# A change to a kernel

A Trainium2 kernel in Tile. Each change is traced through the code before it is run; then its result is given, and at the end why.

## The inputs

From the reference program:

~~~python
D_MODEL = 1024
BATCH = 1
SEQ = 512
DEPTH = 2
N_META = 16
NORM_EPS = 1e-6
CHUNK = 128
CONV_K = 4
N_BRANCH = 4
RWKV_WIDTH = D_MODEL
RWKV_HEAD = 64
RWKV_HEADS = RWKV_WIDTH // RWKV_HEAD
RWKV_W_RANK = 64
RWKV_A_RANK = 64
RWKV_G_RANK = 128
RWKV_V_RANK = 32
RWKV_LN_EPS = 64e-5
SSM_WIDTH = D_MODEL
SSM_HEAD = 64
SSM_HEADS = SSM_WIDTH // SSM_HEAD
SSM_GROUPS = 4
SSM_STATE = 128
RET_HEADS = 8
RET_QK_WIDTH = D_MODEL // 2
RET_V_WIDTH = D_MODEL
RET_QK_HEAD = RET_QK_WIDTH // RET_HEADS
RET_V_HEAD = RET_V_WIDTH // RET_HEADS
ROPE_BASE = 10000.0
LRU_WIDTH = D_MODEL
LRU_BLOCKS = 8
LRU_BLOCK = LRU_WIDTH // LRU_BLOCKS
LRU_C = 8.0
FFN_HIDDEN = -(-8 * D_MODEL // (3 * 256)) * 256
RWKV_SIZES = (RWKV_WIDTH, RWKV_WIDTH, RWKV_WIDTH, RWKV_W_RANK, RWKV_A_RANK, RWKV_G_RANK)
SSM_XBC = SSM_WIDTH + 2 * SSM_GROUPS * SSM_STATE
SSM_SIZES = (SSM_WIDTH, SSM_XBC, SSM_HEADS)
RET_SIZES = (RET_QK_WIDTH, RET_QK_WIDTH, RET_V_WIDTH, RET_V_WIDTH)
~~~

The reference program's inputs, by name, type and shape:

~~~text
x: float32 [1, 512, 1024]
meta: float32 [16, 1024]
norm_mix: float32 [2, 1024]
norm_ffn: float32 [2, 1024]
w_in: float32 [2, 1024, 15632]
rwkv_mu: float32 [2, 3328]
rwkv_w2: float32 [2, 64, 1024]
rwkv_a2: float32 [2, 64, 1024]
rwkv_g2: float32 [2, 128, 1024]
rwkv_vec: float32 [2, 6, 1024]
rwkv_rk: float32 [2, 16, 64]
rwkv_v0: float32 [1, 1024]
rwkv_v1: float32 [1, 1024, 32]
rwkv_v2: float32 [1, 32, 1024]
ssm_conv_w: float32 [2, 4, 2048]
ssm_conv_b: float32 [2, 2048]
ssm_dt_bias: float32 [2, 16]
ssm_a_log: float32 [2, 16]
ssm_d: float32 [2, 16]
ssm_norm: float32 [2, 1024]
lru_conv_w: float32 [2, 4, 1024]
lru_conv_b: float32 [2, 1024]
lru_w_gate: float32 [2, 2, 8, 128, 128]
lru_b_gate: float32 [2, 2, 1024]
lru_lambda: float32 [2, 1024]
w_branch: float32 [2, 4, 1024, 1024]
w_out: float32 [2, 1024, 1024]
w_ffn_in: float32 [2, 1024, 5632]
w_ffn_out: float32 [2, 2816, 1024]
final_norm: float32 [1024]
~~~

## The kernel

This version passes the check below. Parts that the changes do not touch are left out, as marked.

~~~python
import math
from contextlib import ExitStack
import numpy as np
import concourse.bacc as bacc
import concourse.bass as bass
import concourse.tile as tile
from concourse import mybir
from concourse.bass_utils import run_bass_kernel_spmd
F32 = mybir.dt.float32
F32R = mybir.dt.float32r
AF = mybir.ActivationFunctionType
ALU = mybir.AluOpType
PSUM = bass.MemoryType.PSUM
MUL, ADD, SUB, MIN, MAX = ALU.mult, ALU.add, ALU.subtract, ALU.min, ALU.max
DEPTH = 2
D = 1024
NT = 8
T = 528
H2 = 264
META = 16
FH = 2816
NF = FH // 128
C64 = 9
PAD = 48
TP = T + PAD
CL = 88
NC = 6
RWKV0, SSM0, RET0, LRU0, GATE0 = 0, 3328, 6416, 9488, 11536
PCOLS = [
# ... lines 30 to 33 left out
POFF, NPAR = {}, 0
# ... lines 35 to 37 left out
CCOLS = [("ident", 128), ("ones", 128), ("hb", 128), ("cent", 128), ("tri", 128), ("cau", 88),
         ("qdec", 4 * 88), ("kdec", 4 * 88), ("cdec", 4), ("cos", T), ("sin", T)]
COFF, NCST = {}, 0
# ... lines 41 to 43 left out
SOON = 1000
DENSE = 5.4
OTHERS = 8 * (2 * DENSE + 2.6) + DENSE + 4 * (6 * DENSE + 10.4) + 4 * (6 * DENSE + 14.3)
F1, F2, F3 = 48.0, 33.0, 170.0
UV = 2
GK = 2, 3, 3
NCST0 = COFF["qdec"]
def _constants():
    c = np.zeros((128, NCST), np.float32)
    def put(name, a):
        a = np.asarray(a)
        c[: a.shape[0], COFF[name]:COFF[name] + a.shape[1]] = a
# ... lines 56 to 73 left out
    put("cos", np.tile(np.cos(ang), (4, 1)))
    put("sin", np.tile(np.concatenate([-np.sin(ang), np.sin(ang)]), (2, 1)))
    return c
class _Em:
    def __init__(self, ctx, tc, io):
        self.ctx, self.tc, self.nc, self.io = ctx, tc, tc.nc, io
        self.reqs = []
        self.raws, self.nraw = [], 0
        self.wq = None
        self.dq = 0
    def pool(self, name, bufs, space=None, stack=None, side=None):
        kw = {} if space is None else {"space": space}
        if side:
            kw["side"] = side
        return (stack or self.ctx).enter_context(
            self.tc.tile_pool(name=name, bufs=bufs, reuse_waits="tile", **kw))
    def t(self, pool, cols, tag, bufs=None, dt=F32, parts=128):
        shape = [parts] + (list(cols) if isinstance(cols, (list, tuple)) else [cols])
        kw = {} if bufs is None else {"bufs": bufs}
        return pool.tile(shape, dt, tag=tag, name=tag, **kw)
    def soon(self):
        return self.tc.high_priority(offset=SOON)
# ... lines 96 to 111 left out
    def c(self, name, rows=slice(0, 128)):
        w = dict(CCOLS)[name]
        return self.cst[rows, COFF[name]:COFF[name] + w]
    def par(self, name, j=0, n=1, rows=slice(0, 128)):
        o = POFF[name] + j
        return self.pt[rows, o:o + n]
    def load_params(self, l):
        self.pt = self.t(self.cp, NPAR, "par")
        self.nc.sync.dma_start(out=self.pt, in_=self.io["par"][l])
# ... lines 121 to 130 left out
        def ts(out, in_, a, b):
            nc.vector.tensor_scalar(out=out, in0=in_, scalar1=a, scalar2=b, op0=MUL, op1=ADD)
# ... lines 133 to 166 left out
    def load_raw(self):
        raw = self.t(self.wp, [8, 128], "raw", bufs=3)
        self.nc.sync.dma_start(out=raw, in_=self.io["w"][self.nraw])
        self.nraw += 1
        self.raws.append(raw)
    def blocks8(self, reqs):
# ... lines 173 to 176 left out
        self.reqs.extend(reqs + [None] * (8 - len(reqs)))
        hi = self.t(self.wp, [8, 128], "whi", bufs=3, dt=F32R)
        lo = self.t(self.wp, [8, 128], "wlo", bufs=3, dt=F32R)
        n = len(reqs)
        with self.soon():
            nc.scalar.activation(hi[:, :n], raw[:, :n], AF.Copy)
            nc.vector.tensor_tensor(out=lo[:, :n], in0=raw[:, :n], in1=hi[:, :n].bitcast(F32), op=SUB)
        return hi, lo
    def wide(self, n=T):
        ps = self.t(self.psd, [2, 512], "d")
        return ps[:, :, :H2] if n == T else ps[:, 0:1, :n]
    def bank(self, pool):
        return self.t(pool, 512, "s")
    def dense(self, src, c0, X, nk=8, tok=0, n=T, ncol=128):
        nc = self.nc
        name, idx = src
        ps = self.wide(n)
        for k0 in range(0, nk, 8):
            ks = range(k0, min(nk, k0 + 8))
            hi, lo = self.blocks8([(name, idx, k * 128, c0, ncol) for k in ks])
            for k in ks:
                for w, xi in ((hi, 0), (hi, 1), (lo, 0)):
                    xv = v2(X[k][xi][:, tok:tok + n])
                    for h in range(xv.shape[1]):
                        nc.tensor.matmul(ps[:, h], w[:, k - k0], xv[:, h],
                                         start=(k == 0 and w is hi and xi == 0), stop=(k == nk - 1 and w is lo))
        return ps
    def dense_half(self, ws, X, nk, ts):
        ps = self.t(self.psd, [2, 512], "d")[:, 0, :ts.stop - ts.start]
        for k in range(nk):
            hi, lo = ws[k // 8]
            for w, xi in ((hi, 0), (hi, 1), (lo, 0)):
                self.nc.tensor.matmul(ps, w[:, k % 8], X[k][xi][:, ts],
                                      start=(k == 0 and w is hi and xi == 0), stop=(k == nk - 1 and w is lo))
        return ps
    def split(self, x, hpool, htag, ltag, bufs=None, n=T):
        nc = self.nc
        hi = self.t(hpool, T, htag, bufs=bufs, dt=F32R)[:, :n]
        lo = self.t(hpool, T, ltag, bufs=bufs, dt=F32R)[:, :n]
        nc.scalar.activation(hi, x, AF.Copy)
        nc.vector.tensor_tensor(out=lo, in0=x, in1=hi.bitcast(F32), op=SUB)
        return hi, lo
    def halves(self, pool, pairs, use, rows=128):
        n = pairs[0][1].shape[-1]
        w = H2 if n == T else n
        for o in range(0, n, w):
            ps = self.bank(pool)[:rows, :w]
            for i, (lhsT, rhs) in enumerate(pairs):
                self.nc.tensor.matmul(ps, lhsT, rhs[:, o:o + w], start=(i == 0), stop=(i == len(pairs) - 1))
            with self.soon():
                use(ps, slice(o, o + w))
    def norm_begin(self, wname, n):
        self.nw, self.nn, self.nacc = wname, n, None
        self.U = []
    def norm_add(self, j, s, split=True, eng=None):
# ... lines 232 to 234 left out
        if split:
            hi = self.t(self.hp, T, "hh", dt=F32R)[:, :n]
            lo = self.t(self.hp, T, "hl", dt=F32R)[:, :n]
            nc.scalar.activation(hi, s, AF.Copy, scale=self.par(self.nw, j))
            nc.vector.scalar_tensor_tensor(out=lo, in0=s, scalar=self.par(self.nw, j), in1=hi.bitcast(F32),
                                           op0=MUL, op1=SUB)
            self.U.append((hi, lo))
        sq = self.t(self.np, T, "nsq", bufs=3)[:, :n]
        nc.scalar.activation(sq, s, AF.Square)
# ... lines 244 to 246 left out
    def norm_end(self):
        r = self.nr = self.t(self.np, T, "nr")[:, :self.nn]
        with self.soon():
            self.halves(self.psm, [(self.c("ones"), self.nacc)], lambda ps, ts: self.nc.scalar.activation(
                r[:, ts], ps, AF.Ln, bias=self.bias[1e-6], scale=1.0 / D))
            self.nc.scalar.activation(r, r, AF.Exp, scale=-0.5)
    def normed(self, j, s):
        y = self.t(self.np, T, "nhn", bufs=2)[:, :self.nn]
        self.nc.vector.scalar_tensor_tensor(out=y, in0=s, scalar=self.par(self.nw, j), in1=self.nr, op0=MUL, op1=MUL)
        return y
    def conv(self, ps, p, tag, wcol, stride, bcol, j, bufs=None):
        nc = self.nc
        xc = self.t(p, T + 3, tag, bufs=bufs)
        nc.gpsimd.memset(xc[:, T:T + 3], 0.0)
        with self.soon():
            nc.scalar.activation(v2(xc[:, :T]), ps, AF.Identity, bias=self.par(bcol, j),
                                 scale=self.par(wcol, 3 * stride + j))
            for d in (1, 2, 3):
                nc.vector.scalar_tensor_tensor(out=v2(xc[:, d:d + T]), in0=ps,
                                               scalar=self.par(wcol, (3 - d) * stride + j),
                                               in1=v2(xc[:, d:d + T]), op0=MUL, op1=ADD)
        return xc[:, :T]
# ... lines 269 to 274 left out
        ps = self.dense(("w_in", l), LRU0 + j * 128, X)
# ... lines 276 to 308 left out
    def ret_consts(self, p):
        n = NCST - NCST0
        self.rc = self.t(p, n, "rc", bufs=1)
        self.nc.gpsimd.dma_start(out=self.rc, in_=self.io["cst"][:, NCST0:])
    def rcc(self, name, rows=slice(0, 128)):
        o, w = COFF[name] - NCST0, dict(CCOLS)[name]
        return self.rc[rows, o:o + w]
    def rope(self, ps, p, tag, dec, j):
# ... lines 317 to 328 left out
        nc.vector.tensor_tensor(
            out=r.rearrange("p (c x) -> p c x", c=NC), in0=x.rearrange("p (c x) -> p c x", c=NC),
            in1=self.rcc(dec)[:, j * CL:(j + 1) * CL].unsqueeze(1).broadcast_to([128, NC, CL]), op=MUL)
        return r
    def transposes(self, src, use):
        nc = self.nc
        k = src.shape[0]
        for a in range(2):
            ps = self.bank(self.psm)[:CL, :3 * k]
            for c in range(3):
                o = (3 * a + c) * CL
                nc.tensor.transpose(ps[:, c * k:c * k + k], src[:, o:o + CL], self.c("ident")[:k, :k])
            with self.soon():
                use(ps, a)
    def ret(self, l, j, X, p, out):
# ... lines 344 to 366 left out
        def halfview(t, a):
            return t[:, 3 * a:3 * a + 3].rearrange("p c x -> p (c x)")
        self.transposes(kr, lambda ps, a: nc.scalar.activation(halfview(kT, a), ps, AF.Copy))
        vTs, scs = [], []
        for e in range(2):
# ... lines 372 to 376 left out
            for a in range(2):
# ... lines 378 to 382 left out
                with self.soon():
                    nc.vector.tensor_tensor(
                        out=sc[:, a * H2:(a + 1) * H2].rearrange("p (c x) -> p c x", c=3),
                        in0=ps.rearrange("p (c x) -> p c x", c=3),
                        in1=self.c("cau", slice(0, CL)).unsqueeze(1).broadcast_to([CL, 3, CL]), op=MUL)
            scs.append(sc)
            yield 2.2
        R = self.t(p, [NC, 128], "R")
# ... lines 391 to 426 left out
    def group(self, fs, after=False):
        for i, f in enumerate(fs):
            ins = f()
            ins = getattr(ins, "ins", ins)
            if i or after:
                self.tc.add_manual_dep(
                    ins, self.glast.name,
                    mybir.DependencyInfo(mybir.DependencyClass.NoSync, mybir.DependencyReason.DATA),
                    reason="accumulation groups of one bank")
            self.glast = ins
    def ssm_common(self, l, X):
        with ExitStack() as st:
            yield from self._ssm_common(l, X, self.pool("dt", 1, stack=st), self.cp)
    def _ssm_common(self, l, X, p, keep):
        nc = self.nc
        ps = self.dense(("w_in", l), SSM0 + 3072, X, ncol=16)
# ... lines 443 to 460 left out
        self.een = self.t(keep, [16, NC], "een", bufs=1)
        nc.gpsimd.dma_start(out=self.een, in_=end.unsqueeze(0).broadcast_to([128, 16, NC]))
        pt = self.bank(self.psm)
        for i, a in enumerate((ac2, dt)):
# ... lines 465 to 478 left out
    def ssm_xbc(self, l, m, X, p, tag):
        nc = self.nc
        ps = self.dense(("w_in", l), SSM0 + 1024 + m * 128, X)
        xc = self.conv(ps, p, tag, "scw", 16, "scb", m)
        th = self.t(p, T, "M", bufs=3)
        nc.scalar.activation(th, xc, AF.Tanh, scale=0.5)
        nc.vector.scalar_tensor_tensor(out=xc, in0=th, scalar=1.0, in1=xc, op0=ADD, op1=MUL)
        return xc
    def ssm(self, l, g, X, p, out):
# ... lines 488 to 506 left out
        for a in range(2):
# ... lines 508 to 511 left out
            with self.soon():
                nc.vector.scalar_tensor_tensor(
                    out=cbm[:, a * H2:(a + 1) * H2].rearrange("p (c x) -> p c x", c=3),
                    in0=ps.rearrange("p (c x) -> p c x", c=3), scalar=0.25,
                    in1=self.c("cau", slice(0, CL)).unsqueeze(1).broadcast_to([CL, 3, CL]), op0=MUL, op1=MUL)
        BT = self.t(p, [NC, 128], "BT", parts=CL)
        self.transposes(Bs, lambda ps, a: nc.scalar.activation(
            BT[:, 3 * a:3 * a + 3].rearrange("p c x -> p (c x)"), ps, AF.Copy, scale=0.5))
        xdt = self.t(p, [NC, 4, 64], "xdt", parts=CL)
        for e in range(2):
            self.transposes(xs[e], lambda ps, a: nc.vector.tensor_tensor(
                out=xdt[:, 3 * a:3 * a + 3, 2 * e:2 * e + 2, :],
                in0=ps.rearrange("p (c h x) -> p c h x", c=3, h=2),
                in1=self.dtT[:, 3 * a:3 * a + 3, 4 * g + 2 * e:4 * g + 2 * e + 2].unsqueeze(3)
                .broadcast_to([CL, 3, 2, 64]), op=MUL))
        yield 4.0
        S = self.t(p, [NC, 256], "S")
        nc.gpsimd.memset(S[:, 0], 0.0)
        for c in range(NC - 1):
            xde = self.t(p, [4, 64], "xde", bufs=2, parts=CL)
            nc.vector.tensor_tensor(out=xde, in0=xdt[:, c], in1=self.dec[:, c, hs].unsqueeze(2)
                                    .broadcast_to([CL, 4, 64]), op=MUL)
            ps = self.bank(self.psm)[:, :256]
            nc.tensor.matmul(ps, BT[:, c], xde.rearrange("p h x -> p (h x)"), start=True, stop=True)
            with self.soon():
                if c == 0:
                    nc.vector.tensor_copy(S[:, 1], ps)
                else:
                    nc.vector.tensor_tensor(out=S[:, c + 1].rearrange("p (h x) -> p h x", h=4),
                                            in0=S[:, c].rearrange("p (h x) -> p h x", h=4),
                                            in1=self.een[:, hs, c:c + 1].broadcast_to([128, 4, 64]), op=MUL)
                    nc.vector.tensor_tensor(out=S[:, c + 1], in0=S[:, c + 1], in1=ps, op=ADD)
        yield 2.5
        ys = []
        for e in range(2):
# ... lines 547 to 549 left out
            for i in range(2):
                acb = self.t(p, T, "acb")
                nc.gpsimd.dma_start(out=acb, in_=self.acd[h0 + i:h0 + i + 1].broadcast_to([128, T]))
                M = self.t(p, T, "M", bufs=3, parts=CL)
                nc.vector.tensor_tensor(
                    out=M.rearrange("p (c x) -> p c x", c=NC), in0=acb[:CL].rearrange("p (c x) -> p c x", c=NC),
                    in1=self.acT[:, :, h0 + i:h0 + i + 1].broadcast_to([CL, NC, CL]), op=SUB)
                nc.scalar.activation(y[i * 64:i * 64 + 64], acb[i * 64:i * 64 + 64], AF.Exp,
                                     bias=self.bias[math.log(0.5)][i * 64:i * 64 + 64])
                nc.vector.tensor_scalar(out=M, in0=M, scalar1=0.0, scalar2=None, op0=MIN)
                nc.scalar.activation(M, M, AF.Exp)
                nc.vector.tensor_tensor(out=M, in0=M, in1=cbm, op=MUL)
                Ms.append(M)
            for a in range(2):
                ts = slice(a * H2, (a + 1) * H2)
                ps = self.bank(self.psm)[:, :H2]
                for c in range(3 * a, 3 * a + 3):
                    nc.tensor.matmul(ps[:, (c - 3 * a) * CL:(c - 3 * a + 1) * CL], S[:, c, e * 128:e * 128 + 128],
                                     Cs[:, c * CL:(c + 1) * CL], start=True, stop=True)
                with self.soon():
                    nc.vector.tensor_tensor(out=y[:, ts], in0=ps, in1=y[:, ts], op=MUL)
                ps = self.bank(self.psm)[:, :H2]
                for i in range(2):
                    for c in range(3 * a, 3 * a + 3):
                        nc.tensor.matmul(ps[i * 64:i * 64 + 64, (c - 3 * a) * CL:(c - 3 * a + 1) * CL],
                                         xdt[:, c, 2 * e + i], Ms[i][:, c * CL:(c + 1) * CL], start=True, stop=True)
                with self.soon():
                    nc.vector.tensor_tensor(out=y[:, ts], in0=ps, in1=y[:, ts], op=ADD)
            nc.vector.scalar_tensor_tensor(out=y, in0=xs[e], scalar=self.der("dskh", 2 * g + e), in1=y,
                                           op0=MUL, op1=ADD)
            nc.vector.tensor_tensor(out=y, in0=y, in1=zs[e], op=MUL)
            ys.append(y)
            yield 3.0
        sqs = []
        for e in range(2):
            sq = self.t(p, T, "M", bufs=3)
            nc.scalar.activation(sq, ys[e], AF.Square)
            sqs.append((self.c("ones"), sq))
        rs = self.t(p, T, "M", bufs=3)
        self.halves(self.psm, sqs, lambda ps, ts: nc.scalar.activation(
            rs[:, ts], ps, AF.Ln, bias=self.bias[1e-5], scale=1.0 / 1024))
        nc.scalar.activation(rs, rs, AF.Exp, bias=self.bias[math.log(0.5)], scale=-0.5)
        for e in range(2):
            nc.vector.scalar_tensor_tensor(out=ys[e], in0=ys[e], scalar=self.par("snorm", 2 * g + e), in1=rs,
                                           op0=MUL, op1=MUL)
            out.append(self.spill("yb", 2 * g + e, ys[e]))
        yield 1.8
    def shift(self, ps, p, tag, muj, pad, bufs=None):
        nc = self.nc
        r = self.r
        if r is not None:
            y = self.t(self.np, T, "nhn", bufs=2)
            with self.soon():
                nc.vector.tensor_tensor(out=v2(y), in0=ps, in1=v2(r), op=MUL)
            ps = v2(y)
        x = self.t(p, pad + T + 1, tag, bufs=bufs)
        if pad:
            nc.gpsimd.memset(x[:, :pad], 0.0)
        nc.gpsimd.memset(x[:, pad + T:], 0.0)
        with self.soon():
            nc.scalar.activation(v2(x[:, pad:pad + T]), ps, AF.Copy, scale=self.der("omu", muj))
            nc.vector.scalar_tensor_tensor(out=v2(x[:, pad + 1:pad + 1 + T]), in0=ps, scalar=self.par("mu", muj),
                                           in1=v2(x[:, pad + 1:pad + 1 + T]), op0=MUL, op1=ADD)
        return x[:, :pad + T]
    def rwkv_common(self, l, S, p):
        nc = self.nc
        src = ("w_in", l)
        self.m576 = self.t(p, TP, "m576", bufs=1)
        nc.gpsimd.memset(self.m576, 1.0)
        nc.gpsimd.memset(self.m576.rearrange("p (c x) -> p c x", c=C64)[:, :, 0:1], 0.0)
        self.X, self.r = self.U, self.nr
        self.wdad = self.shift(self.dense(src, RWKV0 + 3072, self.X), p, "wdad", 24, 0, bufs=1)
        self.sg = self.shift(self.dense(src, RWKV0 + 3200, self.X), p, "sg", 25, 0, bufs=1)
        nc.scalar.activation(self.wdad[:64], self.wdad[:64], AF.Tanh)
        nc.scalar.activation(self.sg, self.sg, AF.Tanh, scale=0.5)
        nc.vector.tensor_scalar(out=self.sg, in0=self.sg, scalar1=0.5, scalar2=0.5, op0=MUL, op1=ADD)
        def normed():
            self.X = [self.split(self.normed(j, S[j]), self.hp, "hh", "hl") for j in range(NT)]
            self.r = None
        self.then = normed
        if l == 0:
            self.vfd = [self.tc.dram_tile([128, T], F32, name=f"vf{j}") for j in range(NT)]
            return
        self.vod = [self.tc.dram_tile([128, T], F32, name=f"vo{j}") for j in range(NT)]
        v1 = self.t(p, TP + 1, "k")[:, :NT * 32].rearrange("p (j x) -> p j x", j=NT)
        nc.gpsimd.dma_start(out=v1, in_=self.io["v1"])
        acc = [self.bank(self.psr)[:32, :H2] for _ in range(2)]
        for j in range(NT):
            if j == UV:
                normed()
            v = self.shift(self.dense(src, RWKV0 + 2048 + j * 128, self.X), p, "v", 16 + j, PAD)
            nc.gpsimd.dma_start(out=self.vod[j], in_=v[:, PAD:])
            for h in range(2):
                nc.tensor.matmul(acc[h], v1[:, j], v[:, PAD + h * H2:PAD + (h + 1) * H2], start=(j == 0),
                                 stop=(j == NT - 1))
        self.t32 = self.t(p, T, "t32", bufs=1, parts=32)
        for h in range(2):
            nc.scalar.activation(self.t32[:, h * H2:(h + 1) * H2], acc[h], AF.Copy)
    def rwkv_front(self, l, j, p, q):
        nc = self.nc
        m = self.psm
        src = ("w_in", l)
        V = slice(PAD, TP)
        sw = self.t(p, [2, 128], "sw")
        nc.gpsimd.dma_start(out=sw, in_=self.io["rsw"][l, j, :, :2])
        g2 = self.t(p, 128, "g2", bufs=2)
        nc.gpsimd.dma_start(out=g2, in_=self.io["rsw"][l, j, :, 2])
        k = self.shift(self.dense(src, RWKV0 + 1024 + j * 128, self.X), p, "k", 8 + j, PAD)
        if self.r is not None:
            self.then()
        lam = self.t(p, TP, "lam")
        nc.gpsimd.memset(lam[:, :PAD], 0.0)
        lv = lam[:, V]
        self.halves(m, [(sw[0:64, 0], self.wdad[0:64])], lambda ps, ts: nc.scalar.activation(
            lv[:, ts], ps, AF.Tanh, bias=self.der("hw0", j), scale=0.5))
        al = 0.5 * math.exp(-0.5)
        nc.vector.tensor_scalar(out=lam[:, V], in0=lam[:, V], scalar1=al, scalar2=al, op0=MUL, op1=ADD)
        ech = self.t(p, TP, "ech")
        nc.vector.tensor_tensor_scan(out=ech, data0=self.m576, data1=lam, initial=0.0, op0=MUL, op1=ADD)
        E = self.t(q, [C64, 65], "E")
        nc.gpsimd.memset(E[:, :, 0:1], 1.0)
        ech3 = ech.rearrange("p (c x) -> p c x", c=C64)
        nc.scalar.activation(E[:, :, 1:], ech3, AF.Exp, scale=-1.0)
        Pc = self.t(q, C64, "Pc", bufs=2)
        nc.gpsimd.tensor_copy(Pc, E[:, :, 64])
        nc.scalar.activation(ech, ech, AF.Exp, bias=self.bias[math.log(0.5)])
        tha = self.t(p, T, "tha")
        self.halves(m, [(sw[64:128, 0], self.wdad[64:128])], lambda ps, ts: nc.scalar.activation(
            tha[:, ts], ps, AF.Tanh, bias=self.der("na0", j), scale=-0.5))
        kk = self.t(p, TP, "kkn")
        nc.scalar.activation(kk, k, AF.Copy, scale=self.par("kk", j))
        tmp = self.t(p, T, "rtmp")
        nc.scalar.activation(tmp, kk[:, V], AF.Square)
        n2 = self.t(p, TP + 1, "r")[:, :T]
        self.halves(m, [(self.c("hb"), tmp)], lambda ps, ts: nc.vector.tensor_scalar(
            out=n2[:, ts], in0=ps, scalar1=1e-24, scalar2=None, op0=MAX))
        nc.scalar.activation(tmp, n2, AF.Ln)
        nc.scalar.activation(tmp, tmp, AF.Exp, scale=-0.5)
        nc.vector.tensor_tensor(out=kk[:, V], in0=kk[:, V], in1=tmp, op=MUL)
        nc.vector.tensor_scalar(out=tmp, in0=tha, scalar1=self.der("kas", j), scalar2=self.der("kab", j),
                                op0=MUL, op1=ADD)
        nc.vector.tensor_tensor(out=k[:, V], in0=k[:, V], in1=tmp, op=MUL)
        b2 = lam
        nc.gpsimd.memset(b2[:, :PAD], 0.0)
        nc.vector.scalar_tensor_tensor(out=b2[:, V], in0=tha, scalar=-1.0, in1=kk[:, V], op0=ADD, op1=MUL)
        AR = self.t(q, [C64, 3, 64], "AR", bufs=2)
        bk = self.t(q, [C64, 3, 64], "bk")
        def c3(x):
            return x.rearrange("p (c x) -> p c x", c=C64)
        lo, hi = slice(0, 64), slice(64, 128)
        for rows, s in ((lo, 0), (hi, 2)):
            nc.vector.tensor_tensor(out=AR[rows, :, s], in0=c3(kk)[rows], in1=E[rows, :, :64], op=MUL)
            nc.vector.tensor_tensor(out=bk[rows, :, s], in0=c3(b2)[rows], in1=ech3[rows], op=MUL)
        nc.vector.tensor_tensor(out=bk[:, :, 1], in0=c3(k), in1=ech3, op=MUL)
        r = self.shift(self.dense(src, RWKV0 + j * 128, self.X), p, "r", j, PAD)
        nc.vector.tensor_tensor(out=AR[:, :, 1], in0=c3(r), in1=E[:, :, 1:], op=MUL)
        nc.vector.scalar_tensor_tensor(out=tmp, in0=r[:, V], scalar=self.par("rk", j), in1=k[:, V], op0=MUL, op1=MUL)
        if l == 0:
            v = self.shift(self.dense(src, RWKV0 + 2048 + j * 128, self.X), p, "v", 16 + j, PAD)
            nc.gpsimd.dma_start(out=self.vfd[j], in_=v[:, V])
        else:
            v = self.t(p, TP + 1, "v")[:, :TP]
            nc.gpsimd.memset(v[:, :PAD], 0.0)
            nc.gpsimd.dma_start(out=v[:, V], in_=self.vod[j])
            vd = self.t(p, TP + 1, "r")[:, :T]
            nc.gpsimd.dma_start(out=vd, in_=self.vfd[j])
            thv = tha
            self.halves(m, [(sw[0:32, 1], self.t32)], lambda ps, ts: nc.scalar.activation(
                thv[:, ts], ps, AF.Tanh, bias=self.der("hv0", j), scale=0.5))
            nc.vector.tensor_tensor(out=vd, in0=vd, in1=v[:, V], op=SUB)
            nc.vector.scalar_tensor_tensor(out=vd, in0=thv, scalar=1.0, in1=vd, op0=ADD, op1=MUL)
            nc.vector.scalar_tensor_tensor(out=v[:, V], in0=vd, scalar=0.5, in1=v[:, V], op0=MUL, op1=ADD)
        bv = self.t(q, T, "bv", bufs=2)
        vv = v[:, V]
        self.halves(m, [(self.c("hb"), tmp)], lambda ps, ts: nc.vector.scalar_tensor_tensor(
            out=bv[:, ts], in0=ps, scalar=0.5, in1=vv[:, ts], op0=MUL, op1=MUL))
        return g2, AR, bk, Pc, v, bv
    def rwkv_inverse(self, l, j, fr, p, q):
        nc = self.nc
        g2, AR, bk, P, v, bv = fr
        lo, hi = slice(0, 64), slice(64, 128)
        Xm = self.t(q, [C64, 64], "Xm")
        MR = self.t(q, [C64, 2, 64], "MR")
        strict = self.c("tri")[:, :64].unsqueeze(1)
        incl = self.c("tri")[:, 64:].unsqueeze(1)
        blocks = [slice(b, b + 32) for b in range(0, 128, 32)]
        for c0 in range(0, C64, 3):
            cs = slice(c0, c0 + 3)
            for own, opp, h in ((lo, hi, 0), (hi, lo, 1)):
                ps = self.bank(self.psr)[:, :384].rearrange("p (c s x) -> p c s x", c=3, s=2)
                for c in range(c0, c0 + 3):
                    nc.tensor.matmul(ps[:, c - c0], bk[own, c, h:h + 2].rearrange("p s x -> p (s x)"),
                                     AR[own, c, h:h + 2], start=True, stop=True)
                b0, b1 = blocks[2 * h:2 * h + 2]
                nc.vector.tensor_tensor(out=Xm[b1, cs, :32], in0=ps[b1, :, h, 32:],
                                        in1=strict[b1, :, 32:].broadcast_to([32, 3, 32]), op=MUL)
                nc.vector.tensor_tensor(out=Xm[b0, cs], in0=ps[b0, :, h], in1=strict[b0].broadcast_to([32, 3, 64]),
                                        op=MUL)
                nc.vector.tensor_tensor(out=MR[:, cs, h], in0=ps[:, :, 1 - h], in1=incl.broadcast_to([128, 3, 64]),
                                        op=MUL)
                nc.vector.tensor_tensor(out=AR[opp, cs, 2 * h], in0=ps[opp, :, h],
                                        in1=strict[opp].broadcast_to([64, 3, 64]), op=MUL)
        BK = self.t(q, [C64, 2, 64], "BK")
        for c0, n in ((0, 5), (5, 4)):
            for rows, h in ((lo, 0), (hi, 1)):
                ps = self.bank(self.psr).rearrange("p (c x) -> p c x", c=8)
                for c in range(c0, c0 + n):
                    nc.tensor.transpose(ps[:, c - c0], bk[rows, c, h:h + 2].rearrange("p s x -> p (s x)"),
                                        self.c("ident", rows)[:, rows])
                nc.scalar.activation(BK[:, c0:c0 + n, h], ps[:, :n], AF.Copy)
        SU = self.t(q, [C64, 2, 64], "SU")
        nc.gpsimd.memset(SU[lo, 0, 0], 0.0)
        nc.gpsimd.memset(SU[hi, 0, 1], 0.0)
        for c0 in range(0, C64, 8):
            n = min(8, C64 - c0)
            ps = self.bank(self.psr).rearrange("p (c x) -> p c x", c=8)
            for c in range(c0, c0 + n):
                for rows, opp in ((lo, hi), (hi, lo)):
                    nc.tensor.matmul(ps[opp, c - c0], v[rows, c * 64:c * 64 + 64], self.c("cent", rows)[:, rows],
                                     start=True, stop=True)
            nc.scalar.activation(SU[hi, c0:c0 + n, 0], ps[hi, :n], AF.Copy)
            nc.scalar.activation(SU[lo, c0:c0 + n, 1], ps[lo, :n], AF.Copy)
        i = self.ninv
        self.ninv += 1
        xd = self.tc.dram_tile([C64, 128, 32], F32, name=f"xd{i}")
        nd = self.tc.dram_tile([C64, 128, 32], F32, name=f"nd{i}")
        nc.gpsimd.dma_start(out=xd.rearrange("c r t -> r c t"), in_=Xm[:, :, :32])
        nl = 4 * C64
        Xl = self.t(q, 1056, "Xl", parts=nl)
        Nl = self.t(q, 2 * TP, "NS", parts=nl)
        nc.gpsimd.dma_start(out=Xl[:, :1024], in_=xd.rearrange("c (g i) t -> (c g) (i t)", g=4))
        nc.gpsimd.memset(Nl[:, :1024], 0.0)
        nc.gpsimd.memset(Nl[:, :1024:33], 1.0)
        X3, N3 = (x[:, :1024].rearrange("p (i t) -> p i t", i=32) for x in (Xl, Nl))
        for a in range(31, 0, -1):
            w = 32 - a
            pr = self.t(q, 288, "sm", bufs=2, parts=nl)[:, :a * w].rearrange("p (i t) -> p i t", i=a)
            nc.vector.tensor_tensor(out=pr, in0=X3[:, :a, a:a + 1].broadcast_to([nl, a, w]),
                                    in1=N3[:, a:a + 1, a:].broadcast_to([nl, a, w]), op=MUL)
            nc.vector.tensor_tensor(out=N3[:, :a, a:], in0=N3[:, :a, a:], in1=pr, op=ADD)
        nc.gpsimd.dma_start(out=nd.rearrange("c (g i) t -> (c g) (i t)", g=4), in_=Nl[:, :1024])
        NS = self.t(q, 2 * TP, "NS").rearrange("p (a c x) -> p a c x", a=2, c=C64)
        for h in range(2):
            b0, b1 = blocks[2 * h:2 * h + 2]
            nc.gpsimd.memset(NS[b1, 0, :, :32], 0.0)
            nc.gpsimd.dma_start(out=NS[b0, 0, :, :32], in_=nd[:, b0].rearrange("c r t -> r c t"))
            nc.gpsimd.dma_start(out=NS[b1, 0, :, 32:], in_=nd[:, b1].rearrange("c r t -> r c t"))
        return Xm, MR, BK, SU, NS
    def rwkv_back(self, l, j, fr, iv, p, q):
        nc = self.nc
        g2, AR, bk, P, v, bv = fr
        Xm, MR, BK, SU, NS = iv
        lo, hi = slice(0, 64), slice(64, 128)
        blocks = [slice(b, b + 32) for b in range(0, 128, 32)]
        N, S = NS[:, 0], NS[:, 1]
        NTr, G1 = (self.t(q, [C64, 32], "sm", bufs=2) for _ in range(2))
        nc.vector.transpose(NTr, N[:, :, :32])
        def bank():
            return self.bank(self.psr)[:, :C64 * 32].rearrange("p (c x) -> p c x", c=C64)
        ps = bank()
        for h in range(2):
            b0, b1 = blocks[2 * h:2 * h + 2]
            for c in range(C64):
                nc.tensor.matmul(ps[b1, c], Xm[b0, c, 32:], NTr[b0, c], start=True, stop=True)
            nc.scalar.activation(G1[b1], ps[b1], AF.Copy)
        ps = bank()
        for h in range(2):
            b0, b1 = blocks[2 * h:2 * h + 2]
            for c in range(C64):
                nc.tensor.matmul(ps[b0, c], G1[b1, c], N[b1, c, 32:], start=True, stop=True)
            nc.scalar.activation(N[b0, :, 32:], ps[b0], AF.Copy)
        nc.gpsimd.memset(S[:, 0], 0.0)
        halves = ((lo, 0, 0), (hi, 1, 2))
        for c in range(C64):
            ps = self.bank(self.psr)[:, :64]
            self.group([lambda rows=rows, h=h, s=s: nc.tensor.matmul(ps[rows], AR[:, c, s], SU[:, c, h], start=True, stop=True)
                        for rows, h, s in halves[::-1]])
            G = self.t(q, 64, "G", bufs=2)
            nc.vector.tensor_copy(G, ps)
            ps = self.bank(self.psr)[:, :64]
            for rows, h, s in halves:
                nc.tensor.matmul(ps[rows], N[rows, c], G[rows], start=True, stop=True)
            nc.vector.tensor_copy(SU[lo, c, 0], ps[lo])
            nc.vector.tensor_copy(SU[hi, c, 1], ps[hi])
            if c == C64 - 1:
                break
            Pc = P[:, c:c + 1]
            if c:
                PS_ = self.t(q, 64, "PS_", bufs=2)
                nc.gpsimd.tensor_scalar(out=PS_, in0=S[:, c], scalar1=Pc, scalar2=None, op0=MUL)
            ps = self.bank(self.psr)[:, :64]
            self.group([lambda rows=rows, h=h, s=s: nc.tensor.matmul(ps[rows], BK[:, c, h], SU[:, c, h], start=True, stop=True)
                        for rows, h, s in halves[::-1]])
            for rows, h in ((lo, 0), (hi, 1)):
                if c:
                    nc.vector.scalar_tensor_tensor(out=SU[rows, c + 1, h], in0=ps[rows], scalar=Pc[rows],
                                                   in1=PS_[rows], op0=MUL, op1=ADD)
                else:
                    nc.vector.tensor_scalar(out=SU[rows, c + 1, h], in0=ps[rows], scalar1=Pc[rows], scalar2=None,
                                            op0=MUL)
                nc.gpsimd.tensor_copy(S[rows, c + 1], SU[rows, c + 1, h])
        y = self.t(p, T, "wy")
        y2 = self.t(p, T, "wy2")
        for c0, c1 in ((0, 8), (8, 9)):
            ps = self.bank(self.psr)
            for rows, h, s in halves:
                for c in range(c0, c1):
                    o = ps[rows, (c - c0) * 64:(c - c0) * 64 + 64]
                    fs = [lambda: nc.tensor.matmul(o, SU[:, c, h], MR[:, c, h], start=(c == 0), stop=True)]
                    if c:
                        fs.insert(0, lambda: nc.tensor.matmul(o, S[rows, c], AR[rows, c, 1], start=True, stop=False))
                    self.group(fs, after=c > c0)
            a = max(c0 * 64, PAD)
            src = ps[:, a - c0 * 64:(c1 - c0) * 64]
            nc.vector.tensor_copy(y[:, a - PAD:c1 * 64 - PAD], src)
            nc.scalar.activation(y2[:, a - PAD:c1 * 64 - PAD], src, AF.Square)
        return y, y2, bv, g2
    def rwkv_finish(self, j, back):
        nc = self.nc
        y, y2, bv, g2 = back
        self.halves(self.psr, [(self.c("hb"), y2)], lambda ps, ts: nc.scalar.activation(
            y2[:, ts], ps, AF.Ln, bias=self.bias[64e-5], scale=1.0 / 64))
        nc.scalar.activation(y2, y2, AF.Exp, scale=-0.5)
        nc.vector.tensor_tensor(out=y, in0=y, in1=y2, op=MUL)
        nc.vector.scalar_tensor_tensor(out=y, in0=y, scalar=self.par("lnw", j), in1=bv, op0=MUL, op1=ADD)
        self.halves(self.psr, [(g2, self.sg)], lambda ps, ts: nc.vector.scalar_tensor_tensor(
            out=y[:, ts], in0=y[:, ts], scalar=self.par("lnb", j), in1=ps, op0=ADD, op1=MUL))
        return y
    def spill(self, name, j, y):
        d = self.tc.dram_tile([128, y.shape[-1]], F32, name=f"{name}{self.l}_{j}")
        self.nc.gpsimd.dma_start(out=d, in_=y)
        return d
    def gate(self, l, b, m, X, tp, tok, n):
        nc = self.nc
        pg = self.dense(("w_in", l), GATE0 + b * D + m * 128, X, tok=tok, n=n)
        th = self.t(tp, T, "gth")[:, :n]
        with self.soon():
            nc.scalar.activation(v2(th), pg, AF.Tanh, scale=0.5)
            return self.spill(f"g{b}", m, th)
    def branch(self, l, b, Yd, Gd, X, M, tp, yp, tok, n):
        nc = self.nc
        Y = []
        for d in Yd:
            y = self.t(yp, T, "yraw", bufs=3)[:, :n]
            nc.gpsimd.dma_start(out=y, in_=d[:, tok:])
            Y.append(self.split(y, yp, "yh", "yl", n=n))
        for m in range(NT):
            th = self.t(tp, T, "gth")[:, :n]
            if Gd[m] is not None:
                nc.gpsimd.dma_start(out=th, in_=Gd[m])
            else:
                pg = self.dense(("w_in", l), GATE0 + b * D + m * 128, X, tok=tok, n=n)
                nc.scalar.activation(v2(th), pg, AF.Tanh, scale=0.5)
            pz = self.dense(("w_branch", (l, b)), m * 128, Y, n=n)
            if M[m] is None:
                M[m] = self.t(self.ap, T, "acc")[:, :n]
                nc.vector.scalar_tensor_tensor(out=v2(M[m]), in0=v2(th), scalar=1.0, in1=pz, op0=ADD, op1=MUL)
            else:
                nc.vector.scalar_tensor_tensor(out=v2(th), in0=v2(th), scalar=1.0, in1=pz, op0=ADD, op1=MUL)
                nc.vector.tensor_tensor(out=M[m], in0=M[m], in1=th, op=ADD)
            yield
    def others(self, l, X, G, tg, tok, n, YB, YC, YD):
        gates = iter([(b, m) for b in (3, 2, 0, 1) for m in range(NT)])
        def gate(k):
            for _ in range(k):
                b, m = next(gates, (None, None))
                if b is not None:
                    G[b][m] = self.gate(l, b, m, X, tg, tok, n)
                    yield DENSE
        def pool(name):
            self.st2.close()
            self.st2 = ExitStack()
            self.p2 = self.pool(name, 1, stack=self.st2)
        self.st2 = ExitStack()
        pool("lru")
        for j in range(8):
            yield from self.lru(l, j, X, self.p2, YD)
            yield from gate(GK[0])
        self.st2.close()
        yield from self.ssm_common(l, X)
        pool("ret")
        self.ret_consts(self.p2)
        for j in range(4):
            yield from self.ret(l, j, X, self.p2, YC)
            yield from gate(GK[1])
        pool("ssm")
        for g in range(4):
            yield from self.ssm(l, g, X, self.p2, YB)
            yield from gate(GK[2])
    def layer(self, l, S, sst, sd):
        nc = self.nc
        self.l = l
        last = l == DEPTH - 1
        tok = META if last else 0
        n = T - tok
        YA, YB, YC, YD = [], [], [], []
        G = [[None] * NT for _ in range(4)]
        with ExitStack() as st:
            p = self.pool("rwkvp", 1, stack=st, side="right")
            q = self.pool("rwkvq", 1, stack=st, side="right")
            self.rwkv_common(l, S, p)
            fr = self.rwkv_front(l, 0, p, q)
            X = self.X
            sst.close()
            gst = ExitStack()
            tg = self.pool("gates", 1, stack=gst)
            work = self.others(l, X, G, tg, tok, n, YB, YC, YD)
            left, slots = OTHERS + DENSE * min(32, 8 * GK[0] + 4 * GK[1] + 4 * GK[2]), [w for _ in range(NT) for w in (F1, F2)]
            slots[-1] = F3
            def fill():
                nonlocal left
                goal = left * (1 - slots[0] / sum(slots)) if slots else -1e9
                del slots[:1]
                while left > goal:
                    c = next(work, None)
                    if c is None:
                        break
                    left -= c
            for j in range(NT):
                iv = self.rwkv_inverse(l, j, fr, p, q)
                fill()
                bk = self.rwkv_back(l, j, fr, iv, p, q)
                YA.append(self.spill("ya", j, self.rwkv_finish(j, bk)))
                if j + 1 < NT:
                    fr = self.rwkv_front(l, j + 1, p, q)
                fill()
        fill()
        self.st2.close()
        gst.close()
        M = [None] * NT
        yst = ExitStack()
        yp = self.pool("y", 8, stack=yst, side="right")
        tp = self.pool("gate", 3, stack=yst, side="right")
        self.ap = self.pool("acc", 8, stack=yst, side="right")
        for b, y in ((3, YD), (2, YC)):
            for _ in self.branch(l, b, y, G[b], X, M, tp, yp, tok, n):
                pass
        for b, y in ((0, YA), (1, YB)):
            for _ in self.branch(l, b, y, G[b], X, M, tp, yp, tok, n):
                pass
        MX = [self.split(M[m], self.hp, "hh", "hl", n=n) for m in range(NT)]
        yst.close()
        S2 = []
        sst = self.stream()
        with ExitStack() as st:
            p = self.pool("res", 3, stack=st)
            self.norm_begin("nffn", n)
            for m in range(NT):
                s = self.t(p, T, "sold")[:, :n]
                nc.gpsimd.dma_start(out=s, in_=sd[m][:, tok:])
                ps = self.dense(("w_out", l), m * 128, MX, n=n)
                o = self.t(self.sp, T, "acc")[:, :n]
                with self.soon():
                    nc.vector.scalar_tensor_tensor(out=v2(o), in0=ps, scalar=0.5, in1=v2(s), op0=MUL, op1=ADD)
                S2.append(o)
                self.norm_add(m, o)
            self.norm_end()
        with ExitStack() as st:
            p = self.pool("ffn", 22, stack=st)
            X, r = self.U, self.nr
            Fx = []
            for f in range(NF):
                pg = self.dense(("w_ffn_in", l), f * 128, X, n=n)
                g = self.t(p, T, "fg", bufs=2)[:, :n]
                th = self.t(p, T, "fth", bufs=2)[:, :n]
                nc.vector.tensor_tensor(out=v2(g), in0=pg, in1=v2(r), op=MUL)
                nc.scalar.activation(th, g, AF.Tanh, scale=0.5)
                nc.vector.scalar_tensor_tensor(out=th, in0=th, scalar=1.0, in1=g, op0=ADD, op1=MUL)
                nc.gpsimd.tensor_tensor(out=th, in0=th, in1=r, op=MUL)
                pu = self.dense(("w_ffn_in", l), FH + f * 128, X, n=n)
                nc.vector.tensor_tensor(out=v2(th), in0=pu, in1=v2(th), op=MUL)
                Fx.append(self.split(th, p, "fh", "fl", n=n))
            if last:
                self.norm_begin("fnorm", n)
            else:
                self.load_params(l + 1)
                self.derive_params()
                self.norm_begin("nmix", n)
            for m in range(NT):
                if last and m == NT - 1:
                    self.finish(l, Fx, S2, n)
                    break
                ps = self.dense(("w_ffn_out", l), m * 128, Fx, nk=NF, n=n)
                with self.soon():
                    nc.vector.scalar_tensor_tensor(out=v2(S2[m]), in0=ps, scalar=0.5, in1=v2(S2[m]),
                                                   op0=MUL, op1=ADD)
                self.norm_add(m, S2[m], split=not last)
                if not last:
                    nc.gpsimd.dma_start(out=self.sd1[m], in_=S2[m])
            if not last:
                self.norm_end()
        return S2, sst
    def finish(self, l, Fx, S2, n):
        nc = self.nc
        j, w = NT - 1, n // 2
        ws = [self.blocks8([("w_ffn_out", l, k * 128, j * 128, 128) for k in range(k0, min(NF, k0 + 8))])
              for k0 in range(0, NF, 8)]
        tss = [slice(h * w, (h + 1) * w) for h in range(2)]
        pss = [self.dense_half(ws, Fx, NF, ts) for ts in tss]
        pool = (0, 2, 4)
        for i in pool:
            nc.gpsimd.tensor_scalar(out=S2[i], in0=S2[i], scalar1=self.par(self.nw, i), scalar2=None, op0=MUL)
        for ts, ps in zip(tss, pss):
# ... lines 1053 to 1070 left out
    def stream(self):
        sst = ExitStack()
        self.sp = self.pool("s", 8, stack=sst)
        self.np = self.pool("norm", 1, stack=sst)
        return sst
    def trunk(self):
# ... lines 1077 to 1079 left out
        S = []
# ... lines 1081 to 1099 left out
def v2(ap):
    return ap.rearrange("p (h t) -> p h t", h=2 if ap.shape[-1] == T else 1)
NBLK = DEPTH * (122 * 8 + 8 + 256 + 64 + 44 * 8 + 24 * 8)
def _params(a):
    par = np.zeros((DEPTH, 128, NPAR), np.float32)
    def put(l, name, v):
        v = v.reshape(-1, 128).T
        par[l, :, POFF[name]:POFF[name] + v.shape[1]] = v
# ... lines 1108 to 1128 left out
def _pack(a, reqs):
    w = np.zeros((NBLK // 8, 128, 8, 128), np.float32)
    for i, r in enumerate(reqs):
        if r is not None:
            name, idx, k0, c0, n = r
            w[i // 8, :, i % 8, :n] = a[name][idx][k0:k0 + 128, c0:c0 + n]
    return w
def kernel(**inputs):
# ... lines 1137 to 1152 left out
    io = {k: nc.dram_tensor(k, v.shape, F32, kind="ExternalInput").ap() for k, v in arrays.items()}
    io["w"] = nc.dram_tensor("w", (NBLK // 8, 128, 8, 128), F32, kind="ExternalInput").ap()
    io["out"] = nc.dram_tensor("out", (NT, 128, T - META), F32, kind="ExternalOutput").ap()
# ... lines 1156 to 1165 left out
~~~

## The check

Each version is built for the chip and then run in the instruction-level simulator with its race detector on. The run must end, and the outputs must be finite and agree with the reference within bounds. A version can fail by a data race, a semaphore race, a deadlock, NaN or inf, wrong values, a read of memory that it has not written, or a refusal by the build. The simulator fills memory that was never written with NaN and refuses most reads of bytes that still belong to an earlier tile. Tile gives a tile its slot at its first write; tiles of one tag take their slots in the order in which the code first writes them, while other ready work may be reordered; a deadlock over slots is found when the kernel is built. The race detector takes semaphore waits and drains, with what follows from them, as order. Queue order serves between TensorE's matmuls and transposes, except in the row-tile case below; on another engine it does not order a compute instruction's write after an earlier compute instruction's read, whatever the distance. It also counts as data races, when nothing orders them, two engines on one PSUM bank and 32-partition quadrant, reads included; two matmuls from different row tiles of one tiling mode into one bank and quadrant; and two Pool instructions in which different Q7 cores both read or both write the same 16 partitions, the cores being counted from each operand's start partition. A wait on an engine's compute instruction covers its earlier compute instructions. Most reads of SBUF or PSUM bytes last written under another tensor's name are refused, padding included.

## Change 1, to the kernel above

~~~diff
--- before.py
+++ after.py
@@ -749,6 +749,8 @@
                                         op=MUL)
                 nc.vector.tensor_tensor(out=AR[opp, cs, 2 * h], in0=ps[opp, :, h],
                                         in1=strict[opp].broadcast_to([64, 3, 64]), op=MUL)
+        nc.gpsimd.tensor_tensor(out=bk.rearrange("p c s x -> p c (s x)"), in0=bk.rearrange("p c s x -> p c (s x)"),
+                                in1=P.unsqueeze(2).broadcast_to([128, C64, 192]), op=MUL)
         BK = self.t(q, [C64, 2, 64], "BK")
         for c0, n in ((0, 5), (5, 4)):
             for rows, h in ((lo, 0), (hi, 1)):
@@ -833,20 +835,15 @@
             nc.vector.tensor_copy(SU[hi, c, 1], ps[hi])
             if c == C64 - 1:
                 break
-            Pc = P[:, c:c + 1]
-            if c:
-                PS_ = self.t(q, 64, "PS_", bufs=2)
-                nc.gpsimd.tensor_scalar(out=PS_, in0=S[:, c], scalar1=Pc, scalar2=None, op0=MUL)
             ps = self.bank(self.psr)[:, :64]
             self.group([lambda rows=rows, h=h, s=s: nc.tensor.matmul(ps[rows], BK[:, c, h], SU[:, c, h], start=True, stop=True)
                         for rows, h, s in halves[::-1]])
             for rows, h in ((lo, 0), (hi, 1)):
                 if c:
-                    nc.vector.scalar_tensor_tensor(out=SU[rows, c + 1, h], in0=ps[rows], scalar=Pc[rows],
-                                                   in1=PS_[rows], op0=MUL, op1=ADD)
+                    nc.vector.scalar_tensor_tensor(out=SU[rows, c + 1, h], in0=S[rows, c], scalar=P[rows, c:c + 1],
+                                                   in1=ps[rows], op0=MUL, op1=ADD)
                 else:
-                    nc.vector.tensor_scalar(out=SU[rows, c + 1, h], in0=ps[rows], scalar1=Pc[rows], scalar2=None,
-                                            op0=MUL)
+                    nc.vector.tensor_copy(SU[rows, c + 1, h], ps[rows])
                 nc.gpsimd.tensor_copy(S[rows, c + 1], SU[rows, c + 1, h])
         y = self.t(p, T, "wy")
         y2 = self.t(p, T, "wy2")
~~~

### Trace

1. The diff by hunk.
 - Hunk 1, in `rwkv_inverse`: adds one Pool `tensor_tensor` that scales tile `bk` in place by `P`. It touches tag "bk" (`[128, 9, 3, 64]`, viewed as `[128, 9, 192]`) and "Pc" (`[128, 9]`). It stands after the Gram matmuls and before the transposes into `BK`.
 - Hunk 2, in `rwkv_back`: drops the name `Pc` and the tile "PS_" with its Pool producer. For `c > 0` the update becomes `S[rows, c] * P[rows, c:c+1] + ps[rows]`; for `c == 0` it becomes a plain copy of `ps[rows]`. No explicit semaphore changes.

2. The algebra, by hand. The old update is `SU = ps*P + S*P`, with `ps[rows] = BK[:, c, h].T @ SU[:, c, h]`. The output partition of that matmul is the free index of `BK[:, c, h]`. `BK` comes from `nc.tensor.transpose(ps[:, c - c0], bk[rows, c, h:h + 2]...`, so that free index is a partition of `bk` within `rows`, lo for h=0 and hi for h=1. Scaling `bk[p, c]` by `P[p, c]` therefore scales `ps[p]` by `P[p, c]`. At c=0 the new copy yields `P*ps`; at c=4 the update yields `P*S + P*ps`; c=8 breaks before the update. The values on the used path agree up to rounding.

3. Are the Gram matrices disturbed? They read `bk[own, c, h:h + 2]` earlier in the code than the scale, in loops c0 = 0, 3, 6. The scale writes the same tile, so Tile's dependency tracking makes it wait for those TensorE reads. The transposes then wait on the scale as a read after write. `fr` carries `bk` to `rwkv_back`, which unpacks it and does not use it. No consumer is left that wants the unscaled `bk`.

4. `P` as an operand. It is written by `nc.gpsimd.tensor_copy(Pc, E[:, :, 64])` in `rwkv_front`, all 128 partitions and 9 columns. `E[:, :, 1:]` is filled by the Exp activation, so index 64 is written. The view `P.unsqueeze(2).broadcast_to([128, C64, 192])` matches the output shape. Tag "Pc" has two slots and the last reads are still in `rwkv_back`, so its lifetime does not grow.

5. Who writes each byte of `bk` before the new instruction reads it? The writers printed in `rwkv_front` are:
 - in `for rows, s in ((lo, 0), (hi, 2))`: `out=bk[rows, :, s]`, giving partitions 0–63 at s=0 and partitions 64–127 at s=2;
 - `out=bk[:, :, 1]`, giving all partitions at s=1.

 So the written set is lo × {0, 1} and hi × {1, 2}. Left over are `bk[lo, :, 2]` and `bk[hi, :, 0]`, each 9 runs of 64 floats per partition, that is 2304 bytes per partition.

6. Does some later line fill those two corners? The candidate is the loop in `rwkv_inverse`, which writes `Xm`, `MR` and `AR[opp, cs, 2 * h]`. For h=0 it fills `AR[hi, :, 0]`, for h=1 `AR[lo, :, 2]`: exactly the corresponding holes, but of `AR`, not of `bk`. No memset of `bk` appears. Every line between allocation and the added instruction is printed, and `fill` runs only after `rwkv_inverse`. The holes remain.

7. Did the old code ever read them? The matmul at h=0 takes `bk[lo, c, 0:2]`, at h=1 `bk[hi, c, 1:3]`; the transposes take the same slices. These are exactly the written parts, so the passing version never met the holes. The added line takes `bk.rearrange("p c s x -> p c (s x)")` over all 128 partitions and all 192 elements, for every c. At c=0 on partition 0 it reads elements 128–191 (s=2), which have no writer; on partition 64 it reads elements 0–63 (s=0), likewise.

8. Does the harmlessness of those results help? The products land in the same holes and no later matmul or transpose consumes them, so the outputs would not be polluted. The check, however, fails the read itself. At the first trip (l=0, j=0) the bytes are either NaN-filled and never written, or were last written under some earlier tile's name if the omitted setup used that region. At j=1 tag "bk" has one slot (`self.pool("rwkvq", 1, ...)`), so the new tile's holes hold the previous `bk` tile's bytes, which is also a refused read. Either condition is the same class of fault.

9. The rest of hunk 2. `S[rows, c]` is now read by VectorE; it is written by `nc.gpsimd.memset(S[:, 0], 0.0)` and `nc.gpsimd.tensor_copy(S[rows, c + 1], SU[rows, c + 1, h])`. For c=1 the copy from trip 0 precedes it in code, and Tile adds the Pool-to-Vector wait. Operands `S[rows, c]`, `P[rows, c:c + 1]` and `ps[rows]` start at the same partition, 0 or 64. Only one tensor input lies in PSUM, which the Trainium skill's PSUM page allows. The `c == 0` copy is a legal PSUM-to-SBUF move.

10. Engine legality of the added line. Its three operands are in SBUF, so the PSUM bar on GpSimd does not apply. In place with identical element addresses, each Q7 core works on its own 16 partitions from start partition 0. Its Pool neighbours are Pool copies and memsets on other tiles: the later `memset(SU[lo, 0, 0])` and `memset(SU[hi, 0, 1])` start at 0 and 64, each core keeping its own partitions. No cross-core conflict arises here.

11. Weighing. The algebra, the ordering and the second hunk close. The read of `bk[lo, :, 2]` and `bk[hi, :, 0]` is met on every schedule, at the first `rwkv_inverse` call, before any wrong value could reach an output. A NaN report at that instruction is the nearest alternative label, but the cause is a read of bytes that the tile never received. The forecast is a refused read of unwritten memory.

Verdict before the run: it reads memory that it has not written, or goes out of bounds (chance of passing: 4 in 100).

### Result

The version read memory that it had not written, or went out of bounds.

~~~text
RuntimeError: Attempt to read data for sbuf tensor bk_509 (id: 99) accessed memory that's partially uninitialized
~~~

## Trying a fix

Steps 5 to 7 found this fault: `bk_509` is the tile `bk`, whose `[lo, :, 2]` and `[hi, :, 0]` are the uninitialized part. The repair must scale only `bk[rows, :, h:h + 2]`, the parts consumed, before the transposes; filling the unused corners would serve nothing else.

~~~diff
--- before.py
+++ after.py
@@ -750,6 +750,7 @@
                 nc.vector.tensor_tensor(out=AR[opp, cs, 2 * h], in0=ps[opp, :, h],
                                         in1=strict[opp].broadcast_to([64, 3, 64]), op=MUL)
-        nc.gpsimd.tensor_tensor(out=bk.rearrange("p c s x -> p c (s x)"), in0=bk.rearrange("p c s x -> p c (s x)"),
-                                in1=P.unsqueeze(2).broadcast_to([128, C64, 192]), op=MUL)
+        for rows, h in ((lo, 0), (hi, 1)):
+            bkv = bk[rows, :, h:h + 2].rearrange("p c s x -> p c (s x)")
+            nc.vector.tensor_tensor(out=bkv, in0=bkv, in1=P[rows].unsqueeze(2).broadcast_to([64, C64, 128]), op=MUL)
         BK = self.t(q, [C64, 2, 64], "BK")
         for c0, n in ((0, 5), (5, 4)):
~~~

Both instructions read only written slots, and the transposes read exactly those. On Pool, a full-height scale uses core 4 for partitions 64 to 79, where the following `memset(SU[hi, 0, 1], 0.0)` uses core 0; VectorE avoids that pair. No tile is added and all operands of each half share a start partition. The remaining risk is a Pool core race at the `S[hi, c + 1]` copies, now that the `PS_` instruction and its waits are gone. Chance of passing: 82 in 100.

The patched version passed the check.

The run confirms the cure: the scale touches only written slots and no check is loosened; it was not run on a chip. The prescaling and the second hunk stay. What is given up is the Pool placement. The Pool core pair that the forecast names was tested by neither run, so the need for VectorE is not proven. The feared race at the `S[hi, c + 1]` copies did not show.

## Why change 1 failed

The rule comes from the check: most reads of memory that was never written are refused, this Pool `tensor_tensor`'s among them, whether or not the result is used. Before the change every printed read of `bk` took only slices that `rwkv_front` fills, so no memset was needed.

On a chip the stray read by itself would harm no output, by the code: the product is elementwise, its stray results land back in the same holes, and no later matmul or transpose reads them. Not run on a chip.

The trace in hindsight. The forecast was right. Steps 5 and 7 decided it, and the count of 2304 bytes in step 5 holds (9 × 64 × 4). Step 6 errs in saying that `fill` runs only after `rwkv_inverse`: from j = 1 on, `layer` also calls `fill()` between `rwkv_front` and the next `rwkv_inverse`, though `fill` is not handed `bk`, so the holes remain. Step 10 errs in saying that each core keeps its own partitions: the cores are counted from the operand's start partition, so `memset(SU[hi, 0, 1], 0.0)` has core 0 write partitions 64–79, where the added 128-partition instruction has core 4 write, and whether a wait orders the two is not shown. Step 8 left open whether the first refusal would concern unwritten or earlier-tile bytes; the message settles it as uninitialized memory. Its remark on j=1 is not tested, since the failing run stopped at the error. The patched version supports steps 2 and 9: it keeps the second hunk's update and passes. Step 6 errs too in saying that every line in between is printed: after it allocates `bk`, `rwkv_front` calls `dense` and so `blocks8`, some of whose lines are left out, though `blocks8` is not handed `bk` either.

To carry over. When a new operation reads a whole tile that is written in slices, list the slices each writer fills and compare them with the new operand, even where the extra results are never used.
